# A change to a kernel

A Trainium2 kernel in raw Bass. Each change is traced through the code before it is run; then its result is given, and at the end why.

## The inputs

From the reference program:

~~~python
D_MODEL = 1024
BATCH = 1
SEQ = 256
DEPTH = 2
GRID_W = 64
CTX_LEN = 256
N_MIXERS = 2
RET_HEADS = 4
RET_QK_DIM = D_MODEL // RET_HEADS
RET_V_DIM = 2 * D_MODEL // RET_HEADS
RET_CHUNK = 128
NAT_HEAD_DIM = 32
NAT_HEADS = D_MODEL // NAT_HEAD_DIM
NAT_WIN_ROWS = 8
NAT_WIN_COLS = 16
MLP_HIDDEN = 4 * D_MODEL
ROPE_BASE = 10000.0
LN_EPS = 1e-5
DN_ALPHA = (2.0 * DEPTH) ** 0.25
DN_BETA = (8.0 * DEPTH) ** -0.25
N_RET_LAYERS = (DEPTH + 1) // 2
N_NAT_LAYERS = DEPTH // 2
PLE_DIM = 256
D_FF = 2752
M_HEADS = 4
M_HEAD_DIM = 256
M_WIDTH = M_HEADS * M_HEAD_DIM
M_CHUNK = 64
CONV_K = 4
A_Q_HEADS = 16
A_KV_HEADS = 4
A_HEAD_DIM = 64
A_GROUP = A_Q_HEADS // A_KV_HEADS
A_WIDTH = A_Q_HEADS * A_HEAD_DIM
A_KV_WIDTH = A_KV_HEADS * A_HEAD_DIM
WINDOW = 128
A_BLOCK = 128
EPS = 1e-6
N_IN = 4 * M_WIDTH + 2 * M_HEADS + A_WIDTH + 2 * A_KV_WIDTH + 2 * D_MODEL
_drawn_inputs = setup_inputs
def setup_inputs(seed=0):
    out = dict(first_inputs(seed))
    for name, value in second_inputs(seed + 1).items():
        if name != "x":
            out[name + "_2"] = value
    return out
def setup_inputs(seed=0):
    import zlib
    import numpy as np
    out = dict(_drawn_inputs(seed))
    spreads = {}
    factors = {'ada_b': 3.061,
     'nat_rpb': 8.0,
     'ffn1_norm_2': 3.969,
     'mix_norm_2': 3.4,
     'm_conv_b_2': 52.312,
     'm_igate_b_2': 200.0,
     'm_out_norm_2': 5.407,
     'a_q_norm_2': 8.0,
     'a_k_norm_2': 8.0,
     'a_sinks_2': 39.318,
     'ffn2_norm_2': 4.056,
     'ple_norm_2': 36.355}
    for name, (base, spread) in spreads.items():
        noise = np.random.default_rng([zlib.crc32(name.encode()), seed]).standard_normal(out[name].shape)
        drawn = base * np.exp(spread * noise) if base else spread * noise
        out[name] = jnp.asarray(drawn.astype(out[name].dtype))
    for name, factor in factors.items():
        out[name] = (out[name] * factor).astype(out[name].dtype)
    return out
~~~

## The kernel

This version passes the check below. Parts that the changes do not touch are left out, as marked.

~~~python
from contextlib import ExitStack
import numpy as np
import concourse.bass as bass
from concourse import mybir
F32 = mybir.dt.float32
F32R = mybir.dt.float32r
ALU = mybir.AluOpType
ACT = mybir.ActivationFunctionType
AX = mybir.AxisListType.X
P = 128
D = 1024
KT = D // P
T = 256
TT = T // P
BANK = 512
# ... lines 16 to 31 left out
MLP_CHUNKS = 4
# ... lines 33 to 35 left out
MH = 4
# ... lines 37 to 39 left out
AHD = 64
CONV_K = 4
BIG = -1e30
RING = 3
N_LAYER_DMAS = 14
BLOCK = 2048
O_QK, O_V, O_O, O_I, O_AQ, O_AK, O_GM, O_GA = 0, 2048, 3072, 4096, 4104, 5128, 5640, 6664
C_ID, C_ROPE, C_WIN, C_PAIR, C_HEAD, C_ABS, C_REL, C_MF, C_MB, C_TRI = 0, 128, 264, 328, 330, 334, 718, 1102, 1486, 1870
# ... lines 48 to 56 left out
def constants():
# ... lines 58 to 70 left out
    c[0:4, C_PAIR:C_PAIR + 2] = np.tile(np.eye(2), (2, 1))
# ... lines 72 to 83 left out
    def __init__(self, sem, name, loop, unit=1):
        self.sem, self.name, self.loop, self.unit = sem, name, loop, unit
        self.sent = self.taken = 0
    def up(self):
        self.sent += self.unit
        return self.unit
    def at(self, value):
        assert value > 0, self.name
        i, step = self.loop.get("i"), PER_LAYER.get(self.name, 0)
        return value if i is None or not step else i * step + value
    def now(self):
        return self.at(self.sent)
    def next(self, n=1):
        self.taken += n * self.unit
        return self.at(self.taken)
def build(nc, a, out, upto=99, counts=None):
    loop = {}
    with ExitStack() as ctx:
        def sb(name, shape, dt=F32):
            return ctx.enter_context(nc.sbuf_tensor(name, shape, dt))
        signals = {}
        def signal(name, unit=1):
            signals[name] = Signal(ctx.enter_context(nc.semaphore(name)), name, loop, unit)
            return signals[name]
        psum = ctx.enter_context(nc.psum_tensor("psum", [P, 8, BANK], F32))
        raw = sb("raw", [P, RING, BLOCK])
        wgt_hi = sb("wgt_hi", [P, RING, BLOCK], F32R)
        wgt_lo = sb("wgt_lo", [P, RING, BLOCK], F32R)
        X = sb("X", [P, 4, D])
        xh = sb("xh", [P, KT, 2 * T], F32R)
        xl = sb("xl", [P, KT, 2 * T], F32R)
        yh = sb("yh", [P, 4096], F32R)
        yl = sb("yl", [P, 4096], F32R)
        W = sb("W", [P, 13200])
# ... lines 118 to 133 stand in the diff
        act_part = signal("act_part")
        dve_part = signal("dve_part")
        act_own = signal("act_own")
        dve_own = signal("dve_own")
        pool_own = signal("pool_own")
        high_done = signal("high_done")
        split_done = signal("split_done")
        x_ready = signal("x_ready")
        u_ready = signal("u_ready")
        var_ready = signal("var_ready")
        rstd_dve = signal("rstd_dve")
# ... lines 145 to 154 left out
        raw_in = [signal(f"raw_in{s}", 16) for s in range(RING)]
# ... lines 156 to 166 left out
        units = {}
        blocks, split_blocks = [], []
        bank = {"last": [None] * 8}
        owned = {"act": 0, "dve": 0}
        freed = {"act": act_out, "dve": dve_out}
        def open_unit(pe, key, owner):
            b = min((k for k in range(8) if not bank["last"][k] or "full" in units[bank["last"][k]]),
                    key=lambda k: units[bank["last"][k]]["full"] if bank["last"][k] else 0)
            if bank["last"][b]:
                last = units[bank["last"][b]]
                pe.wait_ge(freed[last["owner"]].sem, freed[last["owner"]].at(last["freed"]))
            assert key not in units, key
            units[key] = {"bank": b, "owner": owner}
            bank["last"][b] = key
            return psum[:, b, :]
        def close_unit(key, ins):
            u = units[key]
            owned[u["owner"]] += 1
# ... lines 185 to 191 stand in the diff
            return freed[units[key]["owner"]].at(units[key]["freed"])
        def filled(key):
            return psum_full.at(units[key]["full"])
# ... lines 195 to 209 stand in the diff
            split_blocks[s]["release"] = (weights_used, weights_used.sent) if key is None else (psum_full, units[key]["full"])
        def wblock(w, k0, kn, c0, cn):
            return lambda i: w[k0 * P:(k0 + kn) * P, c0:c0 + cn].rearrange("(k p) n -> p k n", p=P)
        def lblock(w, k0, kn, c0, cn):
            return lambda i: w[i][k0 * P:(k0 + kn) * P, c0:c0 + cn].rearrange("(k p) n -> p k n", p=P)
        def view(lo, a_, b_):
            return W[:, lo:lo + a_ * b_].rearrange("p (a b) -> p a b", a=a_)
        gate_b, ln_gb = view(0, 2, D), view(2048, 2, D)
        r_tab, r_strip = view(2048, 4, 384), view(3584, 2, 384)
# ... lines 219 to 225 stand in the diff
        n_prob, n_probT = view(10240, N_BUFS, 512), X[:, 2:4, :].rearrange("p a (b n) -> p (a b) n", n=512)
        nat_steps = [(qt, h) for h in range(NAT_HEADS) for qt in range(TT)]
        tri = W[:, 0:384]
        l_rows, sink, gbias = W[:, 12976:13104], W[:, 13104:13120], W[:, 13120:13128]
# ... lines 230 to 258 left out
        block = ctx.enter_context(nc.Block())
        start = {}
        @block.tensor
        def _(pe):
            def mm(o, l, r, start_, stop):
                return pe.matmul(o, l, r, start=start_, stop=stop, skip_group_check=True)
# ... lines 265 to 268 left out
            def transposes(key, owner, tiles):
                o = open_unit(pe, key, owner)
                at = 0
                for t in tiles:
                    n, m = t.shape
                    ins = pe.transpose(o[0:m, at:at + n], t, ident[0:n, 0:n])
                    at += n
                close_unit(key, ins)
            def tokens_by_features(name, kts, col0, ncols, tts, oh, ol, owner, mkblock, split_k=None, after=None, ready=None):
                split_k = split_k or [(k, min(4, kts - k)) for k in range(0, kts, 4)]
                for c in range(ncols // BANK):
                    outs = {}
                    for k0, kn_ in split_k:
                        wh, wl, n = take_block(pe, mkblock(k0, kn_, col0 + c * BANK, BANK))
# ... lines 283 to 299 left out
            def features_by_tokens(name, col0, ntiles, n_tok, owner, mkblock, base=0, after=None, ready=None):
                for g in range(ntiles // 2):
                    wh, wl, n = take_block(pe, mkblock(0, KT, col0 + g * 2 * P, 2 * P))
                    for j in range(2):
                        key = (name, base + 2 * g + j)
                        o = open_unit(pe, key, owner)
                        for kt in range(KT):
                            if ready and g == j == 0:
                                pe.wait_ge(out_of(ready(kt)), emptied(ready(kt)))
                            ins = mm3(o[:, 0:n_tok], wh[:, kt, j * P:(j + 1) * P], wl[:, kt, j * P:(j + 1) * P],
                                      xh[:, kt, 0:n_tok], xl[:, kt, 0:n_tok], kt == 0, kt == KT - 1)
                        close_unit(key, ins)
# ... lines 312 to 346 stand in the diff
                        o = open_unit(pe, key, "act")
                        for j in range(4):
                            col = mod[:, layer, part, 4 * c + j, s:s + 1]
# ... lines 350 to 356 left out
                return lambda kt: (name, kt // per)
# ... lines 358 to 398 stand in the diff
                    n = T if s < 2 else 2 * T
                    o = open_unit(pe, ("rs", h, s), "dve")
# ... lines 401 to 408 stand in the diff
                    if tt < 2:
                        pairs = [(s, rs[:, s, tt * P:(tt + 1) * P]) for s in range(4)]
                    else:
                        pairs = [(s, rs[:, s + 2, (tt - 2) * P:(tt - 1) * P]) for s in (2, 3)]
                    for n, (s, l) in enumerate(pairs):
                        ins = mm(o, l, rv[:, s, :], n == 0, n == len(pairs) - 1)
                    close_unit(("ro", h, tt), ins)
                tokens_by_features(("rg", h), KT, 4 * D + h * RET_V, RET_V, range(4), x_op(xh), x_op(xl), "act", wb)
                if h == 0:
                    gates(0, 2, 2)
                pe.wait_ge(out_of(("ro", h, 3)), emptied(("ro", h, 3)))
# ... lines 420 to 425 left out
            pe.wait_ge(x_ready.sem, x_ready.next(4))
            mlp(0, range(4), features_of("h0m", X, range(4)))
# ... lines 428 to 437 stand in the diff
                if qt == 0:
                    pe.wait_ge(q_ready.sem, q_ready.next())
                o = open_unit(pe, ("ns", n), "act")
# ... lines 441 to 488 left out
            def feed_forward(n, ready):
                gate, up, down = (a[f"ffn{n}_w_{x}_2"] for x in ("gate", "up", "down"))
                for g in range(FF_GROUPS):
                    cn, at = (2 * P, P) if g < FF_GROUPS - 1 else (D_FF - 2 * P * g, P // 2)
                    outs = {}
                    for half, w in ((0, gate), (1, up)):
                        wh, wl, s = take_block(pe, lblock(w, 0, KT, g * 2 * P, cn))
# ... lines 496 to 511 left out
                def rows(k0, kn_, c0, cn):
# ... lines 513 to 518 left out
            def hybrid_layer():
# ... lines 520 to 523 left out
                wb = lambda *k: lblock(w, *k)
                ready = normed("mx")
                for g in range(8):
                    wh, wl, s = take_block(pe, wb(0, KT, O_QK + g * 2 * P, 2 * P))
# ... lines 528 to 536 left out
                wh, wl, s = take_block(pe, wb(0, KT, O_I, 2 * MH))
# ... lines 538 to 651 left out
                wh, wl, s = take_block(pe, lblock(a["ple_proj_w_2"], 0, 2, 0, D))
# ... lines 653 to 660 left out
            with pe.Fori(0, DEPTH) as i:
                loop["i"] = i
                pe.wait_ge(act_out.sem, act_out.at(owned["act"]))
                pe.wait_ge(dve_out.sem, dve_out.at(owned["dve"]))
# ... lines 665 to 669 left out
        def _(act):
            def act_(o, i, f=ACT.Copy, **k):
                return nc.scalar.activation(o, i, f, **k)
            def operand(key, dst, affine=()):
                act.wait_ge(psum_full.sem, filled(key))
                o = bank_of(key)
                for n, (c, sc, sh) in enumerate(affine):
                    ins = act_(o[:, c[0]:c[1]], o[:, c[0]:c[1]], ACT.Identity, scale=sc, bias=sh)
                if affine:
                    ins.then_inc(act_own.sem, act_own.up())
# ... lines 680 to 686 stand in the diff
                    if streams == 2:
                        operand((name, kt), xh[:, kt, :],
                                [((s * T, (s + 1) * T), m(1, s), m(0, s)) for s in range(2)])
                    elif kt % 2:
                        k0 = kt - 1
# ... lines 692 to 706 stand in the diff
                for s in range(streams):
                    for c in range(2):
                        act.wait_ge(psum_full.sem, filled(("gate", layer, part, s, c)))
                        o = bank_of(("gate", layer, part, s, c))
                        act_(gate_b[:, s, c * BANK:(c + 1) * BANK], o).then_inc(act_out.sem, act_out.up())
# ... lines 712 to 720 stand in the diff
                    act_(o, o, ACT.Relu).then_inc(act_own.sem, act_own.up())
                    act.wait_ge(act_own.sem, act_own.now())
                    act_(o, o, ACT.Square).then_inc(act_own.sem, act_own.up())
# ... lines 724 to 731 stand in the diff
                    src = a["nat_rpb"][0, h]
                    src = bass.AP(src.tensor, src.offset + (5 - rr) * NAT_BIAS_COLS + 15 - (GRID_W - 1),
                                  [[1, GRID_W], [NAT_BIAS_COLS, 6], [1, GRID_W]])
                    act.dma_start(dst, src).then_inc(bias_in[h % 2].sem, bias_in[h % 2].up())
            for r, x, n in ((0, a["c"], 8), (8, a["c_ctx"].unsqueeze(0), 8), (16, a["ada_b"][0:1], 48), (64, a["ada_b"][1:2], 48)):
                act.dma_start(W[r:r + n, 0:P], x.rearrange("a (r n) -> (a r) n", n=P)).then_inc(rows_in.sem, rows_in.up())
            act.dma_start(cst[:, :], a["consts"][:, 0:C_ABS]).then_inc(const_in.sem, const_in.up())
            act.dma_start(small[:, 0:8], a["ret_decay"].rearrange("a b h -> a (b h)").to_broadcast([P, 8])).then_inc(decay_in.sem, decay_in.up())
            act.dma_start(X[:, 0:TT, :], a["x"][0].rearrange("(t p) n -> p t n", p=P)).then_inc(x_in.sem, x_in.up())
            act.dma_start(X[:, TT:2 * TT, :], a["ctx"][0].rearrange("(t p) n -> p t n", p=P)).then_inc(x_in.sem, x_in.up())
# ... lines 742 to 753 stand in the diff
                    act.wait_ge(dve_part.sem, dve_part.next())
# ... lines 755 to 761 left out
                act_(r_exp[:, 3, :], r_tab[:, 1, :], ACT.Exp, scale=b_pos, bias=b256).then_inc(act_part.sem, act_part.up())
                for name, dst in (("rq", rq), ("rk", rk)):
                    for d in range(2):
# ... lines 765 to 768 left out
                        if prev in units:
                            act.wait_ge(out_of(prev), emptied(prev))
                        sw = r_swap[:, d, :]
# ... lines 772 to 782 stand in the diff
                if h == 0:
# ... lines 784 to 792 left out
            for t in range(KT):
                act.wait_ge(psum_full.sem, filled(("nq", t)))
                act_(rows_of(nq[:, t, :]), turned(bank_of(("nq", t))[:, 0:T]), scale=NAT_HD ** -0.5).then_inc(act_out.sem, act_out.up())
# ... lines 796 to 808 stand in the diff
                    qt, h = nat_steps[n]
                    c = 32 * qt + h
                    act.wait_ge(dve_part.sem, dve_part.next())
                    if n >= N_BUFS:
                        act.wait_ge(psum_full.sem, psum_full.at(units[("nt", n - N_BUFS)]["full"]))
                    o = psum[:, units[("ns", n)]["bank"], :]
                    act_(n_prob[:, n % N_BUFS, :], o, ACT.Exp, bias=small[:, 192 + c:193 + c],
                                      accum_out=small[:, 256 + c:257 + c]).then_inc(act_out.sem, act_out.up())
# ... lines 817 to 819 left out
                if 0 <= m < n_steps:
# ... lines 821 to 824 left out
                    act_(n_probT[:, m % N_BUFS, :], bank_of(("nt", m))).then_inc(act_out.sem, act_out.up())
                m = n - N_LAG
                if m >= 0 and m % 8 == 7:
                    kt = m // 8
                    act.wait_ge(psum_full.sem, filled(("no", kt)))
                    act_(rows_of(yh[:, kt * T:(kt + 1) * T]), turned(bank_of(("no", kt))[:, 0:T])).then_inc(act_part.sem, act_part.up())
# ... lines 831 to 858 left out
            def hybrid_layer():
# ... lines 860 to 934 left out
                for n in range(len(a_groups) + LAG):
# ... lines 936 to 940 left out
                            act.wait_ge(psum_full.sem, psum_full.at(units[("at", n - A_BUFS)]["full"]))
# ... lines 942 to 950 left out
                    if m >= 0 and units[("at", m)]["owner"] == "act":
                        act.wait_ge(psum_full.sem, filled(("at", m)))
# ... lines 953 to 955 left out
                        act_(a_buf(a_probT, m), bank_of(("at", m))).then_inc(act_out.sem, act_out.up())
# ... lines 957 to 964 left out
                for c in range(2):
                    for tt in range(TT):
                        act.wait_ge(psum_full.sem, filled(("pg", c, tt)))
                        act_(sig_g[:, tt, c * BANK:(c + 1) * BANK], bank_of(("pg", c, tt)), ACT.Sigmoid).then_inc(act_out.sem, act_out.up())
# ... lines 969 to 975 left out
        def _(dve):
            v = nc.vector
            split = {"next": 0, "limit": start["split"]}
            def keep_up(key, ahead=2):
                u = units[key]
# ... lines 981 to 986 stand in the diff
                    if s - RING >= split["base"]:
                        sig, val = split_blocks[s - RING]["release"]
                        dve.wait_ge(sig.sem, sig.at(val))
                    r = raw[:, b["slot"], :size]
                    v.tensor_copy(wgt_hi[:, s % RING, :size], r).then_inc(high_done.sem, high_done.up())
                    dve.wait_ge(high_done.sem, high_done.now())
                    v.tensor_tensor(wgt_lo[:, s % RING, :size], r, wgt_hi[:, s % RING, :size], ALU.subtract).then_inc(split_done.sem, split_done.up())
            split["base"] = 0
            def low(key, dst_lo, dst_hi, ahead=2):
# ... lines 996 to 998 left out
                dve.wait_ge(act_part.sem, act_part.next())
                n = int(np.prod(dst_lo.shape[1:]))
                v.tensor_tensor(dst_lo, like(o[:, 0:n], dst_lo), dst_hi, ALU.subtract).then_inc(dve_out.sem, dve_out.up())
            def like(o, dst):
                return o if len(dst.shape) == 2 else o.rearrange("p (a b) -> p a b", a=dst.shape[1])
            def low_scaled(key, cols, lo, hi):
# ... lines 1005 to 1007 left out
                dve.wait_ge(act_part.sem, act_part.next())
# ... lines 1009 to 1011 left out
                ins.then_inc(dve_out.sem, dve_out.up())
            def low_x(name, tts):
                for u in range(KT // (4 // len(tts))):
                    if len(tts) == 4:
# ... lines 1016 to 1030 stand in the diff
                ins.then_inc(dve_own.sem, dve_own.up())
                dve.wait_ge(dve_own.sem, dve_own.now())
            def add_gated(key, tt, c, gate, ahead=2):
# ... lines 1034 to 1038 left out
                v.tensor_tensor(o, o, gate_b[:, s, c * BANK:(c + 1) * BANK], ALU.mult).then_inc(dve_own.sem, dve_own.up())
                dve.wait_ge(dve_own.sem, dve_own.now())
                x = X[:, tt, c * BANK:(c + 1) * BANK]
                v.tensor_tensor(x, o, x, ALU.add).then_inc(dve_out.sem, dve_out.up())
            def add_and_norm(tts, key, gate):
                stats = small[:, 32:32 + 12 * len(tts)].rearrange("p (t s) -> p t s", t=len(tts))
                for c in range(2):
                    for tt in tts:
                        add_gated(key(c, tt), tt, c, gate, 2 - 2 * c)
                        x, st, mv = X[:, tt, :], stats[:, tt, :], small[:, 80 + 2 * tt:82 + 2 * tt]
                        dve.wait_ge(dve_out.sem, dve_out.now())
                        v.bn_stats(st[:, 6 * c:6 * c + 6], X[:, tt, c * BANK:(c + 1) * BANK]).then_inc(dve_own.sem, dve_own.up())
# ... lines 1051 to 1055 left out
                        v.tensor_scalar(small[:, 88 + tt:89 + tt], mv[:, 1:2], LN_EPS, None, ALU.add).then_inc(var_ready.sem, var_ready.up())
                        if tt == tts[0]:
                            dve.wait_ge(ln_in.sem, ln_in.next(2))
                        v.scalar_tensor_tensor(out=x, in0=x, scalar=mv[:, 0:1], in1=ln_gb[:, 0, :],
                                               op0=ALU.subtract, op1=ALU.mult).then_inc(dve_own.sem, dve_own.up())
                        dve.wait_ge(dve_own.sem, dve_own.now())
                        dve.wait_ge(rstd_dve.sem, rstd_dve.next())
                        v.scalar_tensor_tensor(out=x, in0=x, scalar=small[:, 92 + tt:93 + tt], in1=ln_gb[:, 1, :],
                                               op0=ALU.mult, op1=ALU.add).then_inc(x_ready.sem, x_ready.up())
            def mlp(layer, tts):
                n = len(tts) * P
                for c in range(MLP_CHUNKS):
# ... lines 1068 to 1070 left out
                    if c == MLP_CHUNKS - 1:
                        add_and_norm(tts, lambda g, tt: (("down", layer, c), g, tt), gate)
                    else:
# ... lines 1074 to 1081 stand in the diff
            dve.wait_ge(act_part.sem, act_part.next())
            v.tensor_copy(vt[:, 0:112], o[:, 0:112]).then_inc(dve_out.sem, dve_out.up())
            dve.wait_ge(dve_out.sem, dve_out.now())
# ... lines 1085 to 1095 stand in the diff
            for h in range(RET_HEADS):
                dve.wait_ge(act_part.sem, act_part.next())
                v.tensor_tensor(r_exp[:, 0, :], r_exp[:, 0, :], r_tab[:, 2, :], ALU.mult)
                v.tensor_tensor(r_exp[:, 1, :], r_exp[:, 1, :], r_tab[:, 3, :], ALU.mult)
                v.tensor_tensor(r_exp[:, 2, :], r_exp[:, 2, :], r_exp[:, 3, :], ALU.add).then_inc(dve_own.sem, dve_own.up())
# ... lines 1101 to 1104 left out
                for name, dst in (("rq", rq), ("rk", rk)):
                    for d in range(2):
# ... lines 1107 to 1109 left out
                        dve.wait_ge(act_part.sem, act_part.next())
# ... lines 1111 to 1121 left out
                        v.tensor_tensor(lat, lat, sw, ALU.add).then_inc(dve_out.sem, dve_out.up())
                for s in range(4):
# ... lines 1124 to 1128 left out
                    strip = r_strip[:, 0 if s < 2 else 1, lo:lo + T]
                    ins = v.tensor_tensor(rs[:, s, :], o[:, 0:T], strip, ALU.mult)
# ... lines 1131 to 1137 stand in the diff
                    dve.wait_ge(psum_full.sem, filled(("ro", h, tt)))
# ... lines 1139 to 1143 left out
                    ins = v.bn_aggr(mv[:, 2 * tt:2 * tt + 2], st[:, 6 * tt:6 * tt + 6])
                ins.then_inc(dve_own.sem, dve_own.up())
                dve.wait_ge(dve_own.sem, dve_own.now())
                v.tensor_scalar(small[:, 88:92], mv.rearrange("p (t s) -> p t s", s=2)[:, :, 1], LN_EPS, None, ALU.add).then_inc(var_ready.sem, var_ready.up())
                dve.wait_ge(rstd_dve.sem, rstd_dve.next())
                for tt in range(4):
                    o = psum[:, units[("ro", h, tt)]["bank"], :]
                    ins = v.tensor_scalar(o, o, mv[:, 2 * tt:2 * tt + 1], small[:, 92 + tt:93 + tt], ALU.subtract, ALU.mult)
# ... lines 1152 to 1154 left out
                for tt in range(4):
                    dve.wait_ge(out_of((("rg", h), 0, tt)), emptied((("rg", h), 0, tt)))
                    o = psum[:, units[("ro", h, tt)]["bank"], :]
                    v.tensor_tensor(rg[:, tt, :], o, rg[:, tt, :], ALU.mult).then_inc(dve_out.sem, dve_out.up())
# ... lines 1159 to 1170 left out
            v.memset(small[:, 321:322], 0.0).then_inc(tab_free.sem, tab_free.up())
# ... lines 1172 to 1179 stand in the diff
                if this:
                    qt, h = nat_steps[n]
                    keep_up(("ns", n))
# ... lines 1183 to 1188 left out
                    v.tensor_tensor(rows4(o[:, 0:T]), rows4(o[:, 0:T]), b, ALU.add).then_inc(dve_own.sem, dve_own.up())
# ... lines 1190 to 1264 left out
            def hybrid_layer():
# ... lines 1266 to 1369 left out
                for name in (("aq", 0), ("aq", 1), ("ak", 0)):
                    for tt in range(TT):
# ... lines 1372 to 1383 left out
                        if name[0] == "aq":
                            dst = qn[:, tt, name[1] * BANK:(name[1] + 1) * BANK].rearrange("p (h d) -> p h d", d=AHD)
                            v.tensor_tensor(dst, x, r, ALU.mult).then_inc(dve_out.sem, dve_out.up())
                        else:
                            dst = kn[:, tt, :].rearrange("p (h b d) -> p h b d", b=2, d=AHD)
# ... lines 1389 to 1392 left out
                for n in range(len(a_groups) + N_LAG):
# ... lines 1394 to 1414 left out
                        dve.wait_ge(psum_full.sem, filled(("at", m)))
# ... lines 1416 to 1418 left out
                        v.tensor_copy(a_buf(a_probT, m), bank_of(("at", m))).then_inc(dve_out.sem, dve_out.up())
                    done = n - N_LAG
                    if done >= 0:
# ... lines 1422 to 1424 left out
                        if m % per == per - 1:
# ... lines 1426 to 1436 left out
                            dst = U[:, qt, u * BANK:(u + 1) * BANK].rearrange("p (h d) -> p h d", h=8)
# ... lines 1438 to 1477 left out
        def _(pool):
# ... lines 1479 to 1489 left out
            def load_vectors(layer):
                rows = [(V_FFN1, "ffn1_norm_2"), (V_MIX, "mix_norm_2"), (V_CW, "m_conv_w_2"), (V_CB, "m_conv_b_2"),
# ... lines 1492 to 1546 left out
        def _(sp):
            def load(n):
                b = blocks[n]
                if n >= RING:
# ... lines 1551 to 1557 stand in the diff
            if upto >= 1:
                assert all(blocks[start["blocks"] - 1 - k]["release"][0] is split_done for k in range(RING))
# ... lines 1560 to 1565 left out
                sp.wait_ge(dve_out.sem, end)
                sp.wait_ge(lay_in.sem, 16 * N_LAYER_DMAS * (1 + DEPTH))
            else:
                sp.wait_ge(x_ready.sem, x_ready.sent)
# ... lines 1570 to 1592 left out
~~~

## The check

Each version is built for the chip and then run in the instruction-level simulator with its race detector on. The run must end, and the outputs must be finite and agree with the reference within bounds. A version can fail by a data race, a semaphore race, a deadlock, NaN or inf, wrong values, a read of memory that it has not written, or a refusal by the build. The simulator fills memory that was never written with NaN and refuses most reads of bytes that still belong to an earlier tile. The race detector takes semaphore waits and drains, with what follows from them, as order. Queue order serves between TensorE's matmuls and transposes, except in the row-tile case below; on another engine it does not order a compute instruction's write after an earlier compute instruction's read, whatever the distance. It also counts as data races, when nothing orders them, two engines on one PSUM bank and 32-partition quadrant, reads included; two matmuls from different row tiles of one tiling mode into one bank and quadrant; and two Pool instructions in which different Q7 cores both read or both write the same 16 partitions, the cores being counted from each operand's start partition. A wait on an engine's compute instruction covers its earlier compute instructions. Most reads of SBUF or PSUM bytes last written under another tensor's name are refused, padding included.

## Change 1, to the kernel above

~~~diff
--- before.py
+++ after.py
@@ -118,16 +118,13 @@
         cst = sb("cst", [P, C_ABS])
         vt = sb("vt", [P, P])
         mod = sb("mod", [P, DEPTH, 6, KT, 2])
-        silc = sb("silc", [P, KT, 2])
-        sil4 = sb("sil4", [P, KT, 4], F32R)
+        silc = sb("silc", [P, 48])
         small = sb("small", [P, 352])
         yh_pad, yl_pad = xh[0:P // 2, 5, T:2 * T], xl[0:P // 2, 5, T:2 * T]
         ident = cst[:, C_ID:C_ID + P]
-        pair_sum = cst[0:4, C_PAIR:C_PAIR + 2]
         U = X[:, 2:4, :]
         psum_full = signal("psum_full")
         weights_used = signal("weights_used")
-        rows_used = signal("rows_used")
         values_done = signal("values_done")
         act_out = signal("act_out")
         dve_out = signal("dve_out")
@@ -185,7 +182,7 @@
             u["freed"] = owned[u["owner"]]
             ins.then_inc(psum_full.sem, psum_full.up())
             u["full"] = psum_full.sent
-            u["need"] = len(split_blocks)
+            u["need"], u["taken"] = len(split_blocks), len(blocks)
         def out_of(key):
             return freed[units[key]["owner"]].sem
         def emptied(key):
@@ -195,15 +192,23 @@
         def bank_of(key):
             return psum[:, units[key]["bank"], :]
         def take_block(pe, source):
+            s, block = len(split_blocks), fetch(source)
+            block["release"] = (split_done, s + 1)
+            split_blocks.append({"block": block, "release": None})
+            view = lambda t: t[:, s % RING, :block["size"]].rearrange("p (a b) -> p a b", a=block["shape"][1])
+            pe.wait_ge(split_done.sem, split_done.at(s + 1))
+            return view(wgt_hi), view(wgt_lo), s
+        def fetch(source):
             n, shape = len(blocks), source(0).shape
             slot = n % RING
             raw_in[slot].sent += 16
-            blocks.append({"index": n, "source": source, "shape": shape, "size": shape[1] * shape[2], "slot": slot,
-                           "landed": raw_in[slot].sent, "release": (split_done, n + 1)})
-            split_blocks.append({"block": blocks[n], "release": None})
-            view = lambda t: t[:, slot, :blocks[n]["size"]].rearrange("p (a b) -> p a b", a=shape[1])
-            pe.wait_ge(split_done.sem, split_done.at(n + 1))
-            return view(wgt_hi), view(wgt_lo), n
+            blocks.append({"index": n, "source": source, "shape": shape, "size": int(np.prod(shape[1:])), "slot": slot,
+                           "landed": raw_in[slot].sent, "release": None})
+            return blocks[n]
+        def take_raw(pe, source):
+            block = fetch(source)
+            pe.wait_ge(raw_in[block["slot"]].sem, raw_in[block["slot"]].at(block["landed"]))
+            return raw[:, block["slot"], :block["size"]], block
         def release(s, ins=None, key=None):
             if key is None:
                 ins.then_inc(weights_used.sem, weights_used.up())
@@ -219,7 +224,9 @@
         rq, rk = view(4352, 2, 2 * T), view(5376, 2, 2 * T)
         rv, rg, rs = view(6400, 4, RET_V), view(8448, 4, RET_V), view(10496, 6, T)
         r_exp, r_swap = view(10496, 4, 384), view(12032, 2, T)
-        mod_rows = [W[0:4, 12544:12544 + BANK], W[0:4, 10240:10240 + BANK]]
+        mod_rows = [W[:, 12544:12544 + BANK], W[:, 10240:10240 + BANK]]
+        ada_pair = (1, None, 2, None)
+        ada_at = [[(0, 1, 2), (3, 4, 5), (6, 7)], [()] * 3] * 2
         nq, nk, nv = view(0, KT, T), view(2048, KT, 2 * T), view(6144, 4, D)
         n_bias = view(12288, 2, 384)
         n_q = view(11776, 2, T)
@@ -312,35 +319,25 @@
                     release(n, key=key)
                     if after:
                         after(g)
-            def modulation(layer, part, n):
-                c, half = n // 2, n % 2
-                wh, wl, s = take_block(pe, wblock(a["ada_w"][layer], 4 * half, 4, part * D + c * BANK, BANK))
-                key = ("modr", layer, part, c)
-                o = open_unit(pe, key, "act") if half == 0 else bank_of(key)
-                for k in range(4):
-                    kt = 4 * half + k
-                    mm(o[0:4, :], sil4[:, kt, :], wh[:, k, :], kt == 0, False)
-                    ins = mm(o[0:4, :], sil4[:, kt, :], wl[:, k, :], False, kt == KT - 1)
-                if half == 0:
-                    release(s, ins)
+            def modulation(layer, pair, kt):
+                r, block = take_raw(pe, lambda i: a["ada_w"][layer][kt * P:(kt + 1) * P, pair * 2 * D:(pair + 1) * 2 * D])
+                key = ("ada", layer, pair)
+                o = open_unit(pe, key, "act") if kt == 0 else bank_of(key)
+                streams = silc[:, 2 * kt:2 * kt + 32]
+                for j in range(4):
+                    ins = mm(o[32 * j:32 * j + 32, :], streams, r[:, j * BANK:(j + 1) * BANK], kt == 0, kt == KT - 1)
+                if kt < KT - 1:
+                    ins.then_inc(weights_used.sem, weights_used.up())
+                    block["release"] = (weights_used, weights_used.sent)
                 else:
                     close_unit(key, ins)
-                    release(s, key=key)
-                if n == 2:
-                    modulation_columns(layer, part, 0)
-            def modulation_columns(layer, part, c=1):
-                row, key = ("modr", layer, part, c), ("mod", layer, part)
-                pe.wait_ge(out_of(row), emptied(row))
-                o = open_unit(pe, key, "dve") if c == 0 else bank_of(key)
-                for j in range(4):
-                    kt = 4 * c + j
-                    ins = mm(o[:, 2 * kt:2 * kt + 2], mod_rows[layer][:, j * P:(j + 1) * P], pair_sum, True, True)
-                if c == 0:
-                    ins.then_inc(rows_used.sem, rows_used.up())
-                else:
-                    close_unit(key, ins)
+                    block["release"] = (psum_full, units[key]["full"])
+            def modulation_columns(layer, pair):
+                rows = ("ada", layer, pair)
+                pe.wait_ge(out_of(rows), emptied(rows))
+                transposes(("mod", layer, pair), "dve", [mod_rows[layer][:, m * P:(m + 1) * P] for m in range(4)])
             def gates(layer, part, streams):
-                pe.wait_ge(out_of(("mod", layer, part)), emptied(("mod", layer, part)))
+                pe.wait_ge(out_of(("mod", layer, part // 2)), emptied(("mod", layer, part // 2)))
                 for s in range(streams):
                     for c in range(2):
                         key = ("gate", layer, part, s, c)
@@ -358,41 +355,40 @@
             def mlp(layer, tts, ready):
                 n_tok = len(tts) * P
                 for c in range(MLP_CHUNKS):
-                    in_up = {1: 0, 3: 1} if layer == 0 else {}
-                    in_down = {0: 2, 1: 3} if layer == 0 else {}
+                    k0 = 4 * (c % 2)
+                    in_up = {1: k0, 3: k0 + 1} if layer == 0 else {}
+                    in_down = {0: k0 + 2, 1: k0 + 3} if layer == 0 else {}
                     features_by_tokens(("up", layer), c * D, KT, n_tok, "dve",
                                        lambda *k: wblock(a["mlp_w1"][layer], *k), base=c * KT,
-                                       after=lambda b: b in in_up and modulation(1, c, in_up[b]),
+                                       after=lambda b: b in in_up and modulation(1, c // 2, in_up[b]),
                                        ready=ready if c == 0 else None)
                     tokens_by_features(("down", layer, c), KT, 0, D, tts, hid(yh, n_tok), hid(yl, n_tok), "dve",
                                        lambda k0, kn_, c0, cn: wblock(a["mlp_w2"][layer], c * KT + k0, kn_, c0, cn),
-                                       after=lambda b: b in in_down and modulation(1, c, in_down[b]),
+                                       after=lambda b: b in in_down and modulation(1, c // 2, in_down[b]),
                                        ready=lambda kt: (("up", layer), c * KT + kt))
-                    if layer == 0:
-                        modulation_columns(1, c)
+                    if layer == 0 and c % 2:
+                        modulation_columns(1, c // 2)
             pe.wait_ge(const_in.sem, const_in.at(16))
             pe.wait_ge(rows_in.sem, rows_in.at(16 * 4))
             transposes(("vec",), "dve", [W[0:112, 0:P]])
             pe.wait_ge(act_part.sem, act_part.at(1))
             pe.wait_ge(out_of(("vec",)), emptied(("vec",)))
-            pe.wait_ge(x_ready.sem, x_ready.next())
-            for n in range(4):
-                modulation(0, 0, n)
-            for n in range(4):
-                modulation(0, 1, n)
-                if n == 0:
-                    modulation_columns(0, 0)
-            modulation_columns(0, 1)
+            for kt in range(KT):
+                modulation(0, 0, kt)
+            modulation_columns(0, 0)
             pe.wait_ge(x_in.sem, x_in.at(32))
             ready = features_of("h0", X, range(4))
             wb = lambda *k: wblock(a["ret_w_in"][0], *k)
             for h in range(RET_HEADS):
                 features_by_tokens(("rq", h), h * T, 2, 2 * T, "dve", wb, ready=ready if h == 0 else None)
-                modulation(0, 2 + h, 0)
+                for kt in ada_at[h][0]:
+                    modulation(0, ada_pair[h], kt)
                 features_by_tokens(("rk", h), D + h * T, 2, 2 * T, "dve", wb)
-                modulation(0, 2 + h, 1)
+                for kt in ada_at[h][1]:
+                    modulation(0, ada_pair[h], kt)
                 tokens_by_features(("rv", h), KT, 2 * D + h * RET_V, RET_V, range(4), x_op(xh), x_op(xl), "act", wb)
-                modulation(0, 2 + h, 2)
+                for kt in ada_at[h][2]:
+                    modulation(0, ada_pair[h], kt)
                 pe.wait_ge(out_of((("rk", h), 1)), emptied((("rk", h), 1)))
                 pe.wait_ge(out_of((("rv", h), 0, 3)), emptied((("rv", h), 0, 3)))
                 for s in range(4):
@@ -401,8 +397,8 @@
                     for d in range(2):
                         ins = mm(o[:, 0:n], rk[:, d, s * P:(s + 1) * P], rq[:, d, 0:n], d == 0, d == 1)
                     close_unit(("rs", h, s), ins)
-                modulation(0, 2 + h, 3)
-                modulation_columns(0, 2 + h)
+                if h in (0, 2):
+                    modulation_columns(0, ada_pair[h])
                 pe.wait_ge(out_of(("rs", h, 3)), emptied(("rs", h, 3)))
                 for tt in range(4):
                     o = open_unit(pe, ("ro", h, tt), "dve")
@@ -428,10 +424,10 @@
             pe.wait_ge(x_ready.sem, x_ready.next(4))
             wb = lambda *k: wblock(a["nat_w_in"][0], *k)
             features_by_tokens("nq", 0, KT, T, "act", wb, ready=features_of("h1", X, range(4)))
-            features_by_tokens("nk", D, KT, 2 * T, "act", wb, after=lambda b: modulation(1, 4, b))
+            features_by_tokens("nk", D, KT, 2 * T, "act", wb, after=lambda b: modulation(1, 2, b))
             tokens_by_features("nv", KT, 2 * D, D, range(4), x_op(xh), x_op(xl), "act", wb,
-                               after=lambda b: (modulation(1, 5, b), b == 0 and modulation_columns(1, 4)))
-            modulation_columns(1, 5)
+                               after=lambda b: modulation(1, 2, 4 + b))
+            modulation_columns(1, 2)
             pe.wait_ge(out_of(("nv", 1, 3)), emptied(("nv", 1, 3)))
             def nat_scores(n):
                 qt, h = nat_steps[n]
@@ -680,7 +676,7 @@
                     act.wait_ge(act_own.sem, act_own.now())
                 act_(dst, o[:, 0:int(np.prod(dst.shape[1:]))]).then_inc(act_part.sem, act_part.up())
             def operand_x(name, layer, part, streams):
-                dve_owner = ("mod", layer, part + 1)
+                dve_owner = ("mod", layer, (part + 1) // 2)
                 act.wait_ge(out_of(dve_owner), emptied(dve_owner))
                 for kt in range(KT):
                     m = lambda j, s: mod[:, layer, part + j, kt, s:s + 1]
@@ -692,15 +688,12 @@
                         operand((name, kt // 2), xh[:, k0:k0 + 2, 0:T],
                                 [((j * T, (j + 1) * T), mod[:, layer, part + 1, k0 + j, 0:1],
                                   mod[:, layer, part, k0 + j, 0:1]) for j in range(2)])
-            def mod_row(layer, part, c):
-                act.wait_ge(psum_full.sem, filled(("modr", layer, part, c)))
-                before = ("mod", *divmod(6 * layer + part - 1, 6))
-                if c == 1:
-                    act.wait_ge(rows_used.sem, rows_used.next())
-                elif before in units:
+            def mod_row(layer, pair):
+                act.wait_ge(psum_full.sem, filled(("ada", layer, pair)))
+                before = ("mod", *divmod(3 * layer + pair - 1, 3))
+                if before in units:
                     act.wait_ge(psum_full.sem, filled(before))
-                o = bank_of(("modr", layer, part, c))
-                act_(mod_rows[layer], o[0:4, :]).then_inc(act_out.sem, act_out.up())
+                act_(mod_rows[layer], bank_of(("ada", layer, pair))).then_inc(act_out.sem, act_out.up())
             def gates(layer, part, streams, used=None):
                 if used:
                     act.wait_ge(out_of(used), emptied(used))
@@ -712,9 +705,8 @@
             def mlp(layer, tts):
                 n = len(tts) * P
                 for t in range(MLP_CHUNKS * KT):
-                    if layer == 0 and t and t % KT == 0:
-                        mod_row(1, t // KT - 1, 0)
-                        mod_row(1, t // KT - 1, 1)
+                    if layer == 0 and t == 2 * KT:
+                        mod_row(1, 0)
                     kt = t % KT
                     act.wait_ge(psum_full.sem, filled((("up", layer), t)))
                     o = bank_of((("up", layer), t))[:, 0:n]
@@ -724,8 +716,7 @@
                     act.wait_ge(act_own.sem, act_own.now())
                     act_(yh[:, kt * n:(kt + 1) * n], o).then_inc(act_part.sem, act_part.up())
                 if layer == 0:
-                    mod_row(1, MLP_CHUNKS - 1, 0)
-                    mod_row(1, MLP_CHUNKS - 1, 1)
+                    mod_row(1, 1)
             def load_bias(h):
                 for rr in range(2):
                     dst = n_bias[rr * GRID_W:(rr + 1) * GRID_W, h % 2, :].rearrange("p (e k) -> p e k", k=GRID_W)
@@ -742,12 +733,10 @@
             act.dma_start(r_tab, a["consts"][:, C_ABS:C_ABS + 1536].rearrange("p (a b) -> p a b", a=4)).then_inc(tab_in.sem, tab_in.up())
             act.wait_ge(psum_full.sem, filled(("vec",)))
             o = bank_of(("vec",))
-            act_(silc[:, :, :], o[:, 0:16].rearrange("p (s k) -> p k s", s=2), ACT.Silu).then_inc(act_part.sem, act_part.up())
+            act_(silc[:, 0:2 * KT].rearrange("p (k s) -> p k s", s=2), o[:, 0:16].rearrange("p (s k) -> p k s", s=2), ACT.Silu).then_inc(act_part.sem, act_part.up())
             act.wait_ge(decay_in.sem, decay_in.at(16))
             act_(small[:, 8:16], small[:, 0:8], ACT.Exp).then_inc(act_part.sem, act_part.up())
-            for part in range(2):
-                for c in range(2):
-                    mod_row(0, part, c)
+            mod_row(0, 0)
             operand_x("h0", 0, 0, 2)
             for h in range(RET_HEADS):
                 if h == 0:
@@ -772,11 +761,11 @@
                         act_(sw[0:64, :], o[64:128, 0:T])
                         act_(sw[64:128, :], o[0:64, 0:T])
                         act_(dst[:, d, T:2 * T], o[:, T:2 * T]).then_inc(act_part.sem, act_part.up())
-                mod_row(0, 2 + h, 0)
                 for tt in range(4):
                     act.wait_ge(psum_full.sem, filled((("rv", h), 0, tt)))
                     act_(rv[:, tt, :], bank_of((("rv", h), 0, tt))).then_inc(act_out.sem, act_out.up())
-                mod_row(0, 2 + h, 1)
+                if h in (0, 2):
+                    mod_row(0, ada_pair[h])
                 for tt in range(4):
                     act.wait_ge(psum_full.sem, filled((("rg", h), 0, tt)))
                     act_(rg[:, tt, :], bank_of((("rg", h), 0, tt)), ACT.Silu).then_inc(act_out.sem, act_out.up())
@@ -796,13 +785,11 @@
             for t in range(KT):
                 act.wait_ge(psum_full.sem, filled(("nk", t)))
                 act_(nk[:, t, :], bank_of(("nk", t))).then_inc(act_out.sem, act_out.up())
-                if t % 4 == 3:
-                    mod_row(1, 4, t // 4)
             for c in range(2):
                 for tt in range(4):
                     act.wait_ge(psum_full.sem, filled(("nv", c, tt)))
                     act_(nv[:, tt, c * BANK:(c + 1) * BANK], bank_of(("nv", c, tt))).then_inc(act_out.sem, act_out.up())
-                mod_row(1, 5, c)
+            mod_row(1, 2)
             n_steps = len(nat_steps)
             for n in range(n_steps + N_LAG):
                 if n < n_steps:
@@ -981,6 +968,8 @@
                 while split["next"] < min(u["need"] + ahead, split["limit"]):
                     s = split["next"]
                     b = split_blocks[s]["block"]
+                    if b["index"] >= u["taken"] + RING:
+                        break
                     split["next"] += 1
                     size = b["size"]
                     dve.wait_ge(raw_in[b["slot"]].sem, raw_in[b["slot"]].at(b["landed"]))
@@ -1016,15 +1005,19 @@
                         low((name, u), xl[:, u, :], xh[:, u, :], 1)
                     else:
                         low((name, u), xl[:, 2 * u:2 * u + 2, 0:T], xh[:, 2 * u:2 * u + 2, 0:T], 1)
-            def modulation(layer, part):
-                keep_up(("mod", layer, part), 1)
-                dve.wait_ge(psum_full.sem, filled(("mod", layer, part)))
-                o = bank_of(("mod", layer, part))
-                c = 16 + 48 * layer + 8 * part
-                bias = vt[:, c:c + 8].unsqueeze(2).to_broadcast([P, KT, 2])
-                v.scalar_tensor_tensor(
-                    out=mod[:, layer, part], in0=o[:, 0:16].rearrange("p (k s) -> p k s", s=2),
-                    scalar=1.0 if part in (1, 4) else 0.0, in1=bias, op0=ALU.add, op1=ALU.add).then_inc(dve_out.sem, dve_out.up())
+            def modulation(layer, pair):
+                keep_up(("mod", layer, pair), 1)
+                dve.wait_ge(psum_full.sem, filled(("mod", layer, pair)))
+                o = bank_of(("mod", layer, pair)).rearrange("p (m j r) -> p j m r", m=4, j=4)
+                for q in range(2):
+                    part = 2 * pair + q
+                    c = 16 + 48 * layer + 8 * part
+                    for j in range(2):
+                        bias = vt[:, c + 4 * j:c + 4 * j + 4].unsqueeze(2).to_broadcast([P, 4, 2])
+                        ins = v.scalar_tensor_tensor(
+                            out=mod[:, layer, part, 4 * j:4 * j + 4, :], in0=o[:, 2 * q + j, :, 0:2],
+                            scalar=1.0 if part in (1, 4) else 0.0, in1=bias, op0=ALU.add, op1=ALU.add)
+                ins.then_inc(dve_out.sem, dve_out.up())
             def prescale(tts):
                 for tt in tts:
                     ins = v.tensor_scalar(X[:, tt, :], X[:, tt, :], ALPHA, None, ALU.mult)
@@ -1074,8 +1067,9 @@
                         for g in range(2):
                             for tt in tts:
                                 add_gated((("down", layer, c), g, tt), tt, g, gate)
-                    if layer == 0:
-                        modulation(1, c)
+                    if layer == 0 and c % 2:
+                        modulation(1, c // 2)
+            v.memset(silc[:, 2 * KT:48], 0.0)
             keep_up(("vec",))
             dve.wait_ge(psum_full.sem, filled(("vec",)))
             o = bank_of(("vec",))
@@ -1085,11 +1079,7 @@
             dve.wait_ge(act_part.sem, act_part.next())
             v.tensor_scalar(small[:, 16:24], small[:, 8:16], -1.0, None, ALU.mult)
             v.tensor_scalar(small[:, 24:32], small[:, 8:16], -256.0, None, ALU.mult).then_inc(dve_part.sem, dve_part.up())
-            v.tensor_copy(sil4[:, :, 0:2], silc[:, :, :]).then_inc(dve_own.sem, dve_own.up())
-            dve.wait_ge(dve_own.sem, dve_own.now())
-            v.tensor_tensor(sil4[:, :, 2:4], silc[:, :, :], sil4[:, :, 0:2], ALU.subtract).then_inc(x_ready.sem, x_ready.up())
             modulation(0, 0)
-            modulation(0, 1)
             low_x("h0", range(4))
             prescale(range(4))
             rows4 = lambda t: t.rearrange("p (a b) -> p a b", a=ROWS)
@@ -1131,7 +1121,8 @@
                     if s >= 2:
                         ins = v.tensor_tensor(rs[:, s + 2, :], o[:, T:2 * T], r_strip[:, 0, lo:lo + T], ALU.mult)
                     ins.then_inc(dve_out.sem, dve_out.up())
-                modulation(0, 2 + h)
+                if h in (0, 2):
+                    modulation(0, ada_pair[h])
                 st, mv = small[:, 32:56], small[:, 80:88]
                 for tt in range(4):
                     keep_up(("ro", h, tt))
@@ -1172,8 +1163,7 @@
             mlp(0, range(4))
             low_x("h1", range(4))
             prescale(range(2))
-            modulation(1, 4)
-            modulation(1, 5)
+            modulation(1, 2)
             n_steps = len(nat_steps)
             for n in range(n_steps + N_LAG + 1):
                 this, before = n < n_steps, 1 <= n <= n_steps
@@ -1551,7 +1541,9 @@
                     sig, val = blocks[n - RING]["release"]
                     sp.wait_ge(sig.sem, sig.at(val))
                 i = loop.get("i")
-                dst = raw[:, b["slot"], :b["size"]].rearrange("p (a b) -> p a b", a=b["shape"][1])
+                dst = raw[:, b["slot"], :b["size"]]
+                if len(b["shape"]) == 3:
+                    dst = dst.rearrange("p (a b) -> p a b", a=b["shape"][1])
                 sp.dma_start(dst, b["source"](0 if i is None else i)).then_inc(raw_in[b["slot"]].sem, 16)
             for n in range(start.get("blocks", len(blocks))):
                 load(n)
~~~

### Trace

1. Hunks in order.
 - Allocation: `silc` becomes `[P, 48]`; `sil4`, `pair_sum` and `rows_used` go.
 - `close_unit` records `taken`. `fetch` and `take_raw` appear, so block and split indices part.
 - `mod_rows` widens to 128 partitions at W 12544:13056 and 10240:10752. `ada_pair` and `ada_at` appear.
 - PE modulation runs from `raw` in fp32, four column strips per bank, one unit per pair of parts, then four transposes.
 - PE schedules, ACT `mod_row`, DVE `modulation`, the `keep_up` break and the SP destination view follow.

2. Shapes. The source is `[128, 2048]`, so size 2048 = BLOCK. The stationary is `silc[:, 2*kt:2*kt+32]`; kt=0 gives 0:32 and kt=7 gives 14:46, inside 48. The outputs are partitions 0:32, 32:64, 64:96, 96:128 of one bank, 512 columns each. All operands are fp32. The Trainium skill (TensorE, Part 3) allows starts 0/32/64/96 and takes the column tile from the output start. The PSUM page lets different column tiles share a bank and clears bits per written quadrant. `kt == 0` therefore clears only its own strip, four times, and kt=1..7 accumulate.

3. Are all `silc` bytes written? ACT writes 0:16 and DVE `v.memset(silc[:, 2 * KT:48], 0.0)` writes 16:48. PE waits `act_part.at(1)` (the Silu) and `emptied(("vec",))`, a `dve_out` increment issued after the memset. A wait on an engine's compute instruction covers its earlier compute instructions. Rows 2..31 of each strip hold other tiles' values or zeros, all finite. Closed.

4. Layout. Row 32j+r, column 128m+q holds feature 2048·pair + 512j + 128m + q of stream r. Transposing column slice m puts it at partition q, column 128m + 32j + r. DVE views `(m j r) -> p j m r`, r=32, and reads `o[:, 2*q+j, :, 0:2]` as `[P,4,2]`. For part 2·pair+q, strip 2q+j covers k-tiles 4j..4j+3, matching `mod[..., 4*j:4*j+4, :]` and `vt[:, c+4*j : c+4*j+4]`. The scalar 1.0 stays on parts 1 and 4. Only one tensor input is in PSUM. Values agree; fp32 operands replace the split products.

5. Is every kt issued? `ada_at` is a two-entry list doubled: h=0 and h=2 issue 0,1,2 / 3,4,5 / 6,7, while h=1 and h=3 issue none. MLP chunk 0 gives 0..3, chunk 1 gives 4..7, and chunks 2 and 3 repeat this for pair 1. For nk, groups 0..3 give 0..3. For nv, is `after` called twice or four times? Its calls are left out, but the old text completed part 5 with `modulation(1,5,b)`, which needs b=0..3, so it fires per block and `4 + b` gives 4..7. MLP then uses b=0,1 as the first two down blocks, still in order.

6. Owner counts. ACT's closing order at h=0 is rv×4, ada, rg×4, gate×4; ACT frees rv, `mod_row`, rg, gates. DVE's is rq, rk, rs, mod, ro, and DVE follows it. In MLP, ACT owns only ada; DVE ends each odd chunk with mod after the downs. In NAT, ada closes after nv (the old code needed closes before `after` too), and ACT runs `mod_row(1, 2)` after nv. The counts match.

7. Bank deadlock? An open ada unit lacks "full", so `open_unit` skips it and seven banks remain. Four down outputs fit. The second four down outputs may wait for one bank of the first four, which DVE frees without needing the second. During ro and rg, which need eight banks together, ada is closed. No cycle.

8. SP and raw slots. Blocks 0..7 are raw, the first split block is index 8, slot 2, and it waits for block 5's `weights_used` value 6. The increment sits on strip j=3; matmuls complete in program order, so the older strips' reads are over. kt=7 releases through `psum_full`. PE waits on `landed` before reading, and the next DMA on that slot follows the release, so no slot has two DMAs in flight.

9. Can `keep_up` hang? For ("vec",), need=0 and taken=0: index 8 ≥ 3, break. For ("mod",0,0), need=0, ahead 1, taken=8: index 8 < 11, so block 8 is split. In general an accepted block depends on block index−3 < taken, consumed before that unit closes. Blocks with s < need have index < taken, so the break never withholds what the unit itself requires.
 At h=0, after rq come three raw blocks, so rk's block waits for the next `keep_up`. Those calls for rq, rk and rs are in left-out lines. For ro they are printed, and the two rg blocks follow ro with no raw block between.

10. End of MLP 0. ACT sits in `mod_row(1, 1)`, while DVE waits `rstd_dve.next()`. The last ada block is in the first half of chunk 3's down, so it precedes DVE's second-half additions. PE closes ada without that rstd. In NAT, DVE's `keep_up(("mod",1,2),1)` splits all nk and nv blocks while PE depends only on ACT. Closed.

11. Wider `mod_rows`. 12544:13056: `r_swap` ends at 12544 and `rs` at 12032. `n_bias` and `l_rows` overlap it, both for later phases; `n_bias` also overlaps `r_swap`, so its load belongs after retention, though that first load is left out. 10240:10752 overlaps `rg[:,3,256:]`, `rs` and `r_exp`. ACT writes it after `filled(("ada",1,0))`, a PE point past the retention reads, with DVE's writes ordered through PE's waits. `n_prob[:,0,:]` shares it: ACT's first Exp waits `dve_part`, which DVE raises after `modulation(1, 2)` waited for the transposes. Second writes wait for `filled(before)`: (0,1) waits for ("mod",0,0), (1,1) for ("mod",1,0).

12. Consumers. `operand_x` part 0 waits for pair 0, part 3 for pair (3+1)//2 = 2, whose later `dve_out` count covers pair 1. Gates on parts 2 and 5 wait for pairs 1 and 2; at h=0, pair 1's DVE work precedes ro. The removed `x_ready` increment and wait leave together, as do the `dve_own` and `rows_used` pairs.

13. Loop state. The RING assertion looks at the last three blocks before the loop; they are mlp(1) blocks with `split_done`, since mlp(1) issues no raw block. The hybrid block count is unchanged. `start["split"]` and `start["blocks"]` are separate names; their assignment is left out. Space: `silc` grows by 128 bytes and `sil4` gives back 128.

14. Forecast: nothing printed fails. The riskiest access is PE reading `raw` directly among DVE's split blocks, closed by PE's wait on `landed` with the `weights_used` and `psum_full` releases. The remaining doubt is the builder's handling of the strip at partition 96 and the unseen `keep_up` calls.

Verdict before the run: it passes the check (chance of passing: 79 in 100).

### Result

The version passed the check. It also gave the right result on a Trainium2 chip.

## Why change 1 passed

A near version failed with a data race:

~~~text
PsumBankConflict: PSUM bank conflict (core 0): PE WRITE(psum) and the earlier DVE WRITE(psum) both use PSUM bank 1, partitions 0-31, and nothing orders them: the earlier instruction is DVE instruction #69 and engine PE is only synchronized with DVE instructions through #68.
[cut]
~~~

From that version to this one (the hunks that bear on the fault; 4 others are left out):

~~~diff
--- before.py
+++ after.py
@@ -398,6 +398,6 @@
                         ins = mm(o[:, 0:n], rk[:, d, s * P:(s + 1) * P], rq[:, d, 0:n], d == 0, d == 1)
                     close_unit(("rs", h, s), ins)
-                for kt in ada_at[h][3]:
-                    modulation(0, ada_pair[h], kt)
+                if h in (0, 2):
+                    modulation_columns(0, ada_pair[h])
                 pe.wait_ge(out_of(("rs", h, 3)), emptied(("rs", h, 3)))
                 for tt in range(4):
@@ -410,6 +410,4 @@
                         ins = mm(o, l, rv[:, s, :], n == 0, n == len(pairs) - 1)
                     close_unit(("ro", h, tt), ins)
-                if h in (0, 2):
-                    modulation_columns(0, ada_pair[h])
                 tokens_by_features(("rg", h), KT, 4 * D + h * RET_V, RET_V, range(4), x_op(xh), x_op(xl), "act", wb)
                 if h == 0:
@@ -1122,4 +1122,6 @@
                         ins = v.tensor_tensor(rs[:, s + 2, :], o[:, T:2 * T], r_strip[:, 0, lo:lo + T], ALU.mult)
                     ins.then_inc(dve_out.sem, dve_out.up())
+                if h in (0, 2):
+                    modulation(0, ada_pair[h])
                 st, mv = small[:, 32:56], small[:, 80:88]
                 for tt in range(4):
@@ -1135,6 +1137,4 @@
                 dve.wait_ge(dve_own.sem, dve_own.now())
                 v.tensor_scalar(small[:, 88:92], mv.rearrange("p (t s) -> p t s", s=2)[:, :, 1], LN_EPS, None, ALU.add).then_inc(var_ready.sem, var_ready.up())
-                if h in (0, 2):
-                    modulation(0, ada_pair[h])
                 dve.wait_ge(rstd_dve.sem, rstd_dve.next())
                 for tt in range(4):
~~~

PE numbers the DVE frees in closing order: `owned[u["owner"]] += 1`, then `u["freed"]`. The rule comes from the code: DVE must raise `dve_out` in that same order.

In the near version PE closed `ro` 0 to 3 and then the pair's `mod`. DVE ran `modulation` before the `ro` results were finished. With N frees before, `ro` 0 was numbered N+1, but `modulation`'s increment supplied N+1.

The message fits. #68 is likely the last `scalar_tensor_tensor` of `modulation`, carrying the increment. #69 is likely the next DVE instruction, `v.tensor_scalar(o, o, mv[...` for `ro` 0, a PSUM write. The PE write is likely the fourth `rg` unit at h=0. The near version's `ada_at` is not printed; if its last entry closed ada after rs 3, the oldest closed units were rs 2, rs 3, ada and then `ro` 0, and if ada closed before rs they were rs 1, rs 2, rs 3 and then `ro` 0. The message names neither key.

The passing version puts `modulation_columns(0, ada_pair[h])` after rs and before ro on PE, and `modulation(0, ada_pair[h])` in the same place on DVE. Both sides then run rs, mod, ro. The h=0 `rg` units take the banks of rs 1, rs 2, rs 3 and mod, and leave all four `ro` banks alone.

The trace in hindsight. Step 6 decided it: it set PE's closing order beside DVE's freeing order, "rq, rk, rs, mod, ro", which is exactly what the near version breaks. Step 7 gave the bank side without counting where mod's bank goes among ro and rg; that count closes too.

Steps 5, 9, 11 and 13 rested partly on left-out lines: the `after` calls of nv, the `keep_up` calls for rq, rk and rs, the first bias load, and the assignments of `start` with the last blocks before the loop. The pass settles these for the simulator. The pass, which includes the build, settles the doubt about the builder's handling of the strip at partition 96, and the chip's right result agrees.

To carry over. When a change moves a unit that shares a counting semaphore with others of its owner, list the closing order on PE beside the increment order on the owner, because a wait by count is met by whichever increment comes first. Then count which bank the next opened units reuse.
